# Attention phase: preparation of the neighbourhood bias tables moved to another engine, and normalisation of the differential heads folded into their later RMS norm

A Trainium2 kernel in raw Bass, reviewed for correctness before it was run.

## The reference

~~~python
import math
import numpy as np
import jax
import jax.numpy as jnp
from jax import lax
D_MODEL = 1024
BATCH = 1
SEQ = 512
DEPTH = 2
GRID_W = 64
CTX_LEN = 256
EPS = 1e-6
A_HEADS = 4
A_QK_DIM = 64
A_V_DIM = 2 * A_QK_DIM
B_HEADS = 8
B_HEAD_DIM = 64
A_Q_W = A_HEADS * 2 * A_QK_DIM
A_V_W = A_HEADS * A_V_DIM
B_W = B_HEADS * B_HEAD_DIM
ATTN_SPLITS = [A_Q_W, 2 * A_Q_W, 2 * A_Q_W + A_V_W, 2 * A_Q_W + A_V_W + B_W, 2 * A_Q_W + A_V_W + 2 * B_W]
ATTN_IN_W = 2 * A_Q_W + A_V_W + 3 * B_W
ATTN_OUT_W = A_V_W + B_W
Q_BLOCK = 128
NA_ROWS = 8
NA_COLS = 16
ROPE_BASE = 10000.0
CHUNK = 128
C_GROUPS = 8
C_WIDTH = D_MODEL
C_GROUP_W = C_WIDTH // C_GROUPS
PEER_HEADS = 8
N_KEYS = 128
N_EXPERTS = N_KEYS * N_KEYS
PEER_KEY_DIM = 256
PEER_HALF = PEER_KEY_DIM // 2
PEER_TOPK = 16
PEER_BLOCK = 128
N_ATTN_LAYERS = (DEPTH + 1) // 2
N_CHUNK_LAYERS = DEPTH // 2
kernel_name = "hybrid_diffattn_natten_chunkgmlp_peer_prefix"
def rms_norm(x):
    xf = x.astype(jnp.float32)
    y = xf * lax.rsqrt(jnp.mean(xf * xf, axis=-1, keepdims=True) + EPS)
    return y.astype(x.dtype)
def layer_norm(x, g, b):
    xf = x.astype(jnp.float32)
    mu = jnp.mean(xf, axis=-1, keepdims=True)
    var = jnp.mean(jnp.square(xf - mu), axis=-1, keepdims=True)
    return ((xf - mu) * lax.rsqrt(var + EPS)).astype(x.dtype) * g + b
def modulate(h, shift, scale):
    return rms_norm(h) * (1 + scale) + shift
def adaln(cond, w_mod, b_mod):
    return jnp.split(jax.nn.silu(cond) @ w_mod + b_mod, 6, axis=-1)
def axial_rope_tables(n_tokens, dim):
    axis_dim = dim // 2
    inv_freq = 1.0 / (ROPE_BASE ** (jnp.arange(0, axis_dim, 2, dtype=jnp.float32) / axis_dim))
    t = jnp.arange(n_tokens)
    row = (t // GRID_W).astype(jnp.float32)
    col = (t % GRID_W).astype(jnp.float32)
    ang = jnp.stack([row[:, None] * inv_freq, col[:, None] * inv_freq], axis=1)
    return jnp.cos(ang), jnp.sin(ang)
def apply_axial_rope(x, cos, sin):
    shp = x.shape
    xr = x.reshape(shp[:-1] + (2, 2, shp[-1] // 4)).astype(jnp.float32)
    x1, x2 = xr[..., 0, :], xr[..., 1, :]
    out = jnp.stack([x1 * cos - x2 * sin, x2 * cos + x1 * sin], axis=-2)
    return out.reshape(shp).astype(x.dtype)
def split_heads_ab(z):
    b, n, _ = z.shape
    qa, ka, va, qb, kb, vb = jnp.split(z, ATTN_SPLITS, axis=-1)
    qa = qa.reshape(b, n, A_HEADS, 2, A_QK_DIM).transpose(0, 2, 3, 1, 4)
    ka = ka.reshape(b, n, A_HEADS, 2, A_QK_DIM).transpose(0, 2, 3, 1, 4)
    va = va.reshape(b, n, A_HEADS, A_V_DIM).transpose(0, 2, 1, 3)
    qb = qb.reshape(b, n, B_HEADS, B_HEAD_DIM).transpose(0, 2, 1, 3)
    kb = kb.reshape(b, n, B_HEADS, B_HEAD_DIM).transpose(0, 2, 1, 3)
    vb = vb.reshape(b, n, B_HEADS, B_HEAD_DIM).transpose(0, 2, 1, 3)
    return qa, ka, va, qb, kb, vb
def merge_heads_ab(oa, ob, w_out):
    b, _, n, _ = oa.shape
    oa = oa.transpose(0, 2, 1, 3).reshape(b, n, A_V_W)
    ob = ob.transpose(0, 2, 1, 3).reshape(b, n, B_W)
    return jnp.concatenate([oa, ob], axis=-1) @ w_out
def diff_attention(q, k, v, lam, lam_init, subln_g):
    b, h, _, nq, d = q.shape
    scale = d ** -0.5
    qb = jnp.moveaxis(q.reshape(b, h, 2, nq // Q_BLOCK, Q_BLOCK, d), 3, 0)
    def one_block(q_blk):
        s = jnp.einsum("bhmqd,bhmkd->bhmqk", q_blk, k).astype(jnp.float32) * scale
        p = jax.nn.softmax(s, axis=-1)
        a = p[:, :, 0] - lam * p[:, :, 1]
        return jnp.einsum("bhqk,bhkd->bhqd", a.astype(v.dtype), v)
    o = lax.map(one_block, qb)
    o = jnp.moveaxis(o, 0, 2).reshape(b, h, nq, 2 * d)
    return rms_norm(o) * subln_g * (1.0 - lam_init)
def neighbourhood_attention(q, k, v, k_ctx, v_ctx, rpb):
    b, h, n, d = q.shape
    rows = n // GRID_W
    wr = min(NA_ROWS, rows)
    nk = wr * NA_COLS
    scale = d ** -0.5
    qg = q.reshape(b, h, rows, GRID_W, d)
    kg = k.reshape(b, h, rows, GRID_W, d)
    vg = v.reshape(b, h, rows, GRID_W, d)
    cols = np.arange(GRID_W)
    col_start = np.clip(cols - NA_COLS // 2, 0, GRID_W - NA_COLS)
    col_idx = col_start[:, None] + np.arange(NA_COLS)[None, :]
    rpb_cols = rpb[:, :, col_idx - cols[:, None] + (NA_COLS - 1)]
    def one_row(r):
        r0 = jnp.clip(r - wr // 2, 0, rows - wr)
        k_nb = lax.dynamic_slice_in_dim(kg, r0, wr, axis=2)[:, :, :, col_idx]
        v_nb = lax.dynamic_slice_in_dim(vg, r0, wr, axis=2)[:, :, :, col_idx]
        q_r = lax.dynamic_index_in_dim(qg, r, axis=2, keepdims=False)
        bias = jnp.take(rpb_cols, r0 + jnp.arange(wr) - r + (NA_ROWS - 1), axis=1)
        s_loc = (jnp.einsum("bhqd,bhrqwd->bhqrw", q_r, k_nb).astype(jnp.float32) * scale
                 + jnp.transpose(bias, (0, 2, 1, 3)).astype(jnp.float32))
        s_ctx = jnp.einsum("bhqd,bhkd->bhqk", q_r, k_ctx).astype(jnp.float32) * scale
        s = jnp.concatenate([s_loc.reshape(b, h, GRID_W, nk), s_ctx], axis=-1)
        p = jax.nn.softmax(s, axis=-1).astype(v.dtype)
        p_loc = p[..., :nk].reshape(b, h, GRID_W, wr, NA_COLS)
        return (jnp.einsum("bhqrw,bhrqwd->bhqd", p_loc, v_nb)
                + jnp.einsum("bhqk,bhkd->bhqd", p[..., nk:], v_ctx))
    o = lax.map(one_row, jnp.arange(rows))
    return jnp.transpose(o, (1, 2, 0, 3, 4)).reshape(b, h, n, d)
def dense_attention(q, k, v):
    s = jnp.einsum("bhqd,bhkd->bhqk", q, k).astype(jnp.float32) * (q.shape[-1] ** -0.5)
    return jnp.einsum("bhqk,bhkd->bhqd", jax.nn.softmax(s, axis=-1).astype(v.dtype), v)
def mixer_diff_na(xl, xc, w_in, w_out, lam, lam_init, subln_g, rpb, need_ctx):
    qa_l, ka_l, va_l, qb_l, kb_l, vb_l = split_heads_ab(xl @ w_in)
    qa_c, ka_c, va_c, qb_c, kb_c, vb_c = split_heads_ab(xc @ w_in)
    cos, sin = axial_rope_tables(xl.shape[1], A_QK_DIM)
    qa_l = apply_axial_rope(qa_l, cos, sin)
    ka_l = apply_axial_rope(ka_l, cos, sin)
    ka_all = jnp.concatenate([ka_l, ka_c], axis=3)
    va_all = jnp.concatenate([va_l, va_c], axis=2)
    oa_l = diff_attention(qa_l, ka_all, va_all, lam, lam_init, subln_g)
    ob_l = neighbourhood_attention(qb_l, kb_l, vb_l, kb_c, vb_c, rpb)
    out_l = merge_heads_ab(oa_l, ob_l, w_out)
    if not need_ctx:
        return out_l, None
    oa_c = diff_attention(qa_c, ka_c, va_c, lam, lam_init, subln_g)
    ob_c = dense_attention(qb_c, kb_c, vb_c)
    return out_l, merge_heads_ab(oa_c, ob_c, w_out)
def chunk_spatial_gating(x, w_in, b_in, ln_g, ln_b, w_s, b_s, w_out):
    b, n, _ = x.shape
    z = jax.nn.gelu(x @ w_in + b_in)
    u, v = jnp.split(z, 2, axis=-1)
    v = layer_norm(v, ln_g, ln_b).reshape(b, n // CHUNK, CHUNK, C_GROUPS, C_GROUP_W)
    sv = jnp.einsum("gpq,bnqgc->bnpgc", w_s, v) + b_s.T[:, :, None]
    return (u * sv.reshape(b, n, C_WIDTH)) @ w_out
def peer(x, w_query, sub_keys, u_emb, v_emb):
    b, n, d = x.shape
    xt = x.reshape(b * n // PEER_BLOCK, PEER_BLOCK, d)
    def one_block(xb):
        q = (xb @ w_query).reshape(PEER_BLOCK, PEER_HEADS, 2, PEER_HALF)
        s = jnp.einsum("thpd,hpkd->thpk", q, sub_keys).astype(jnp.float32)
        s1, i1 = lax.top_k(s[:, :, 0], PEER_TOPK)
        s2, i2 = lax.top_k(s[:, :, 1], PEER_TOPK)
        cand = (s1[..., :, None] + s2[..., None, :]).reshape(PEER_BLOCK, PEER_HEADS, PEER_TOPK * PEER_TOPK)
        sc, flat = lax.top_k(cand, PEER_TOPK)
        e = (jnp.take_along_axis(i1, flat // PEER_TOPK, axis=-1) * N_KEYS
             + jnp.take_along_axis(i2, flat % PEER_TOPK, axis=-1))
        g = jax.nn.softmax(sc, axis=-1)
        a = jax.nn.gelu(jnp.einsum("thkd,td->thk", u_emb[e], xb).astype(jnp.float32))
        return jnp.einsum("thk,thkd->td", (g * a).astype(xb.dtype), v_emb[e])
    return lax.map(one_block, xt).reshape(b, n, d)
def setup_inputs(seed: int = 0) -> dict:
    key = jax.random.key(seed)
    ks = jax.random.split(key, 26)
    D = D_MODEL
    La, Lc = N_ATTN_LAYERS, N_CHUNK_LAYERS
    def nrm(k, shape, s):
        return jax.random.normal(k, shape, jnp.float32) * s
    return {
        "x": nrm(ks[0], (BATCH, SEQ, D), 1.0),
        "c": nrm(ks[1], (BATCH, D), 1.0),
        "ctx": nrm(ks[2], (BATCH, CTX_LEN, D), 1.0),
        "c_ctx": nrm(ks[3], (D,), 1.0),
        "w_mod": nrm(ks[4], (DEPTH, D, 6 * D), D ** -0.5),
        "b_mod": nrm(ks[5], (DEPTH, 6 * D), 0.02),
        "attn_w_in": nrm(ks[6], (La, D, ATTN_IN_W), D ** -0.5),
        "attn_w_out": nrm(ks[7], (La, ATTN_OUT_W, D), ATTN_OUT_W ** -0.5),
        "lambda_q1": nrm(ks[8], (La, A_QK_DIM), 0.1),
        "lambda_k1": nrm(ks[9], (La, A_QK_DIM), 0.1),
        "lambda_q2": nrm(ks[10], (La, A_QK_DIM), 0.1),
        "lambda_k2": nrm(ks[11], (La, A_QK_DIM), 0.1),
        "subln_g": 1.0 + nrm(ks[12], (La, A_V_DIM), 0.05),
        "na_rpb": nrm(ks[13], (La, B_HEADS, 2 * NA_ROWS - 1, 2 * NA_COLS - 1), 0.5),
        "chunk_w_in": nrm(ks[14], (Lc, D, 2 * C_WIDTH), D ** -0.5),
        "chunk_b_in": nrm(ks[15], (Lc, 2 * C_WIDTH), 0.02),
        "chunk_ln_g": 1.0 + nrm(ks[16], (Lc, C_WIDTH), 0.05),
        "chunk_ln_b": nrm(ks[17], (Lc, C_WIDTH), 0.02),
        "chunk_w_s": nrm(ks[18], (Lc, C_GROUPS, CHUNK, CHUNK), CHUNK ** -0.5),
        "chunk_b_s": 1.0 + nrm(ks[19], (Lc, C_GROUPS, CHUNK), 0.05),
        "chunk_w_out": nrm(ks[20], (Lc, C_WIDTH, D), C_WIDTH ** -0.5),
        "peer_w_query": nrm(ks[21], (DEPTH, D, PEER_HEADS * PEER_KEY_DIM), D ** -0.5),
        "peer_sub_keys": nrm(ks[22], (DEPTH, PEER_HEADS, 2, N_KEYS, PEER_HALF), PEER_HALF ** -0.5),
        "peer_u": nrm(ks[23], (DEPTH, N_EXPERTS, D), D ** -0.5),
        "peer_v": nrm(ks[24], (DEPTH, N_EXPERTS, D), PEER_HEADS ** -0.5),
        "final_norm_g": 1.0 + nrm(ks[25], (D,), 0.05),
    }
def reference(x, c, ctx, c_ctx, w_mod, b_mod, attn_w_in, attn_w_out, lambda_q1, lambda_k1,
              lambda_q2, lambda_k2, subln_g, na_rpb, chunk_w_in, chunk_b_in, chunk_ln_g, chunk_ln_b,
              chunk_w_s, chunk_b_s, chunk_w_out, peer_w_query, peer_sub_keys, peer_u, peer_v,
              final_norm_g):
    h, hc = x, ctx
    for i in range(DEPTH):
        is_attn = i % 2 == 0
        need_ctx = any(j % 2 == 0 for j in range(i + 1, DEPTH))
        sh1, sc1, g1, sh2, sc2, g2 = [m[:, None, :] for m in adaln(c, w_mod[i], b_mod[i])]
        if is_attn or need_ctx:
            csh1, csc1, cg1, csh2, csc2, cg2 = adaln(c_ctx, w_mod[i], b_mod[i])
        if is_attn:
            a = i // 2
            lam_init = 0.8 - 0.6 * math.exp(-0.3 * i)
            lam = (jnp.exp(jnp.sum(lambda_q1[a] * lambda_k1[a]).astype(jnp.float32))
                   - jnp.exp(jnp.sum(lambda_q2[a] * lambda_k2[a]).astype(jnp.float32)) + lam_init)
            out_l, out_c = mixer_diff_na(modulate(h, sh1, sc1), modulate(hc, csh1, csc1),
                                         attn_w_in[a], attn_w_out[a], lam, lam_init, subln_g[a],
                                         na_rpb[a], need_ctx)
        else:
            m = i // 2
            cw = (chunk_w_in[m], chunk_b_in[m], chunk_ln_g[m], chunk_ln_b[m], chunk_w_s[m], chunk_b_s[m], chunk_w_out[m])
            out_l = chunk_spatial_gating(modulate(h, sh1, sc1), *cw)
            out_c = chunk_spatial_gating(modulate(hc, csh1, csc1), *cw) if need_ctx else None
        h = h + g1 * out_l
        h = h + g2 * peer(modulate(h, sh2, sc2), peer_w_query[i], peer_sub_keys[i], peer_u[i], peer_v[i])
        if need_ctx:
            hc = hc + cg1 * out_c
            hc = hc + cg2 * peer(modulate(hc, csh2, csc2), peer_w_query[i], peer_sub_keys[i], peer_u[i], peer_v[i])
    return rms_norm(h) * final_norm_g
_drawn_inputs = setup_inputs
def setup_inputs(seed=0):
    import zlib
    import numpy as np
    out = dict(_drawn_inputs(seed))
    spreads = {}
    factors = {'lambda_k1': 5.891, 'lambda_q2': 6.397, 'chunk_b_in': 3.39, 'chunk_ln_b': 4.607}
    for name, (base, spread) in spreads.items():
        noise = np.random.default_rng([zlib.crc32(name.encode()), seed]).standard_normal(out[name].shape)
        drawn = base * np.exp(spread * noise) if base else spread * noise
        out[name] = jnp.asarray(drawn.astype(out[name].dtype))
    for name, factor in factors.items():
        out[name] = (out[name] * factor).astype(out[name].dtype)
    return out
~~~

## The kernel before

This version passed the check below.

Parts that the change does not touch are left out, as marked.

~~~python
import math
from contextlib import ExitStack
import numpy as np
import concourse.bass as bass
from concourse import mybir
F32 = mybir.dt.float32
F32R = mybir.dt.float32r
BF16 = mybir.dt.bfloat16
F16 = mybir.dt.float16
U32 = mybir.dt.uint32
ACT = mybir.ActivationFunctionType
ALU = mybir.AluOpType
AX = mybir.AxisListType.X
P = 128
D = 1024
KT = D // P
T = 512
TT = T // P
TC = 256
TK = T + TC
KK = TK // P
CW = 512
NMOD = 6 * D // CW
GRID_W = 64
NA_ROWS, NA_COLS = 8, 16
HA, HB, DH = 4, 8, 64
QK_SCALE = DH ** -0.5
LAM_INIT = 0.8 - 0.6 * math.exp(-0.3 * 0)
EPS = 1e-6
PH, NKEY, TOPK = 8, 128, 16
HP = 2 * PH
NE = NKEY * NKEY
DEPTH = 2
NEG = -3.0e38
MASKED = -1.0e30
RING = 3
PARTS = 4
TOK = 8
NB = P // TOK
NT = NE // P
NG = NKEY // 2
CHT = 32
TD = T - P
RD = TT - 1
NCHT = TD // CHT
NGRP = 8
HOTS_AT = 56
REST_AT = HOTS_AT + 1
EXP_AT = {13: 0, 25: 1, 37: 2, 49: 3}
TURN_AT = {40: 1, 51: 2, 53: 3}
LEAD = 112
NPK = PH * TOPK
SUM_AT = 8
NVROW = 4
NVRAW = 5
GPIECE = 2
NHI = NKEY // TOPK
GSCALE = float(2 ** 15)
FULL, SHORT = 4, 4
NCAND = FULL * TOPK + (TOPK - FULL) * SHORT
BASE = 17408
# ... lines 62 to 72 left out
def backbone(nc, a, out):
    with ExitStack() as ctx:
        def sb(name, kib, shape, dt=F32):
            return nc.alloc_sbuf_tensor_at(name, shape, dt, offset=BASE + int(kib * 1024))
        def sem(name):
            return ctx.enter_context(nc.semaphore(name))
# ... lines 79 to 185 left out
        S = sb("S", 108, [P, HP, TT, NKEY])
# ... lines 187 to 217 left out
        G_dram = nc.dram_tensor("G_scratch", (DEPTH, NCHT, P, NKEY, CHT), F32, kind="Internal").ap()
        act_dram = [nc.dram_tensor(f"act_scratch{layer}", (NT, P, T), F32, kind="Internal").ap()
                    for layer in range(DEPTH)]
        ps = ctx.enter_context(nc.psum_tensor("ps", [P, 8, T], F32))
# ... lines 222 to 225 left out
        o_bank = ps[:, 7, 0:P]
        osums = ps[:, 7, P:P + HA * TT]
        NIN, NOUT, NQ, NGI = 6, 2, 4, 4
        chunks = ([("attn_in", 0, c) for c in range(NIN)] + [("attn_out", 0, c) for c in range(NOUT)]
                  + [("query", 0, c) for c in range(NQ)] + [("gate_in", 0, c) for c in range(NGI)]
                  + [("gate_out", 0, c) for c in range(NOUT)] + [("query", 1, c) for c in range(NQ)])
        W_IN = 0
        W_OUT = NIN
        W_Q0 = W_OUT + NOUT
        W_GIN = W_Q0 + NQ
        W_GOUT = W_GIN + NGI
        W_Q = [W_Q0, W_GOUT + NOUT]
        NFIRST = 2 * D // CW
        NCH = DEPTH * NMOD
# ... lines 240 to 250 left out
        IN_BANKS = 6
# ... lines 252 to 299 left out
        ROPE_AT = {KT + 1 + 4 * r: r for r in range(2 * HA)}
# ... lines 301 to 312 left out
        FIRST_ORDER = (2, 3, 0, 1)
# ... lines 314 to 330 left out
        rspread_mm = sem("rspread_mm")
        oms_ready = sem("oms_ready")
        spread_ready = sem("spread_ready")
        spread_mm = sem("spread_mm")
        orms_ready = sem("orms_ready")
        var_ready = sem("var_ready")
        std_ready = sem("std_ready")
        rinv_ready = sem("rinv_ready")
        x_scaled = sem("x_scaled")
        x_ready = sem("x_ready")
        proj_mm = sem("proj_mm")
        proj_out = sem("proj_out")
        rope_raw = sem("rope_raw")
        rope_mm = sem("rope_mm")
        rope_out = sem("rope_out")
        bias_in = [sem(f"bias_in{n}") for n in range(2)]
        score_mm = sem("score_mm")
        nmax_ready = sem("nmax_ready")
        exp_done = sem("exp_done")
        probs_ready = sem("probs_ready")
        probsT_mm = sem("probsT_mm")
        probsT_ready = sem("probsT_ready")
        av_mm = sem("av_mm")
        o_out = sem("o_out")
        osq_ready = sem("osq_ready")
        osum_mm = sem("osum_mm")
        o_normed = sem("o_normed")
        h_mm = sem("h_mm")
        h_added = sem("h_added")
        q_mm = sem("q_mm")
        q_out = sem("q_out")
        keys_in = sem("keys_in")
        score_done = sem("score_done")
        S_ready = sem("S_ready")
        gate_logits = sem("gate_logits")
        gate_exp = sem("gate_exp")
        pick_ready = sem("pick_ready")
        pickT_out = sem("pickT_out")
        bias_used = sem("bias_used")
        bank_shared = sem("bank_shared")
        H_step = sem("H_step")
        pickT_mm = sem("pickT_mm")
        hot_ready = sem("hot_ready")
        G_mm = sem("G_mm")
        G_out = sem("G_out")
        G_stored = [sem(f"G_stored{n}") for n in range(2)]
        act_done = sem("act_done")
        idx_ready = sem("idx_ready")
        picked_in = [sem(f"picked_in{h}") for h in range(PH)]
        vrow_in = [sem(f"vrow_in{n}") for n in range(NVROW)]
        acc_done = sem("acc_done")
        H_hi = sem("H_hi")
        act_stored = [sem(f"act_stored{n}") for n in range(2)]
        act_in = [sem(f"act_in{n}") for n in range(4)]
        mix_hi = sem("mix_hi")
        mix_split = sem("mix_split")
        mix_used = sem("mix_used")
        o_hi = sem("o_hi")
        o_split = sem("o_split")
        y_hi = sem("y_hi")
        y_split = sem("y_split")
        x_split = sem("x_split")
        xin_split = sem("xin_split")
        in_hi = sem("in_hi")
        in_split = sem("in_split")
        in_used = sem("in_used")
        U_in = [sem(f"U_in{n}") for n in range(3)]
        V_in = [sem(f"V_in{n}") for n in range(NVRAW)]
        G_in = [sem(f"G_in{n}") for n in range(2)]
        U_hi = sem("U_hi")
        U_split = sem("U_split")
        U_rest = sem("U_rest")
        V_hi = sem("V_hi")
# ... lines 404 to 424 left out
        SOON = NP1 + PARTS
        PART_AT = {m: -1 if m < SOON else 1 + (m - SOON) * (NIN * KT - 4) // (PARTS * NCH - SOON)
                   for m in range(NP1, PARTS * NCH)}
        MOD_AT = {i: min(max(PART_AT[PARTS * i + PARTS - 1] + 3, 2), NIN * KT - 1) for i in range(NFIRST, NCH)}
        units = []
        for h in range(HA):
            for qt in range(TT):
                units.append(("diff", h, qt))
        for h in range(HB // 2):
            for qt in range(TT):
                units.append(("near", h, qt))
        NU = len(units)
        HEAD_END = HA * TT
        K_ORDER = [HA, 0, 1, HA + 1, 2, 3, HA + 2, HA + 3]
        SPLIT_AT = {22: 2, 24: 1, 26: 2, 28: 1, 30: 1}
        MEAN_AT, ROOT_AT, INV_AT = HEAD_END + 1, HEAD_END + 2, HEAD_END + 3
        NORM_AT = {20: 0, 22: 1, 24: 2, 26: 3}
        def maps(u):
            return 1 if units[u][0] == "diff" else 2
        def pieces(u):
            return ((0, 4), (4, KK)) if maps(u) == 1 else ((0, 4), (4, 8), (8, 2 * KK))
# ... lines 446 to 448 left out
        NORMS = [(hT, T, xm, 0, sh1, sc1, 0), (ctxT, TC, xc, 0, sh1, sc1, 1), (hT, T, xm, 0, sh2, sc2, 0),
                 (hT, T, xm, 1, sh1, sc1, 0), (hT, T, xm, 1, sh2, sc2, 0), (hT, T, xm, None, None, None, 0)]
        PAIRS = (0, 2, 4)
        SUMMED = (0, 2, 4, 6, 7)
        def squares(n, k):
            return sq8[n % 2][k][:, :] if n >= 2 else sq0[:, k % 2, 0:NORMS[n][1]]
        RINV = [rinv, rinvc, rinv, rinv, rinv, rinv]
        NORM_BANK = [6, 6, 0, 2, 0, 2]
        SPLIT_AS = {0: (xinhi, xinlo), 1: (xchi, xclo), 2: (xhi, xlo), 3: (ghi, glo), 4: (xhi, xlo)}
        MIX = [(W_OUT, h_mm, 4), (W_OUT + 1, h_mm, KT), (W_GIN, v_mm, TT), (W_GIN + 1, v_mm, 2 * TT),
# ... lines 459 to 468 left out
        NW = HP + NT
# ... lines 470 to 476 left out
        R_BANK = 6
# ... lines 478 to 505 left out
        def _(sp):
# ... lines 507 to 550 left out
            for h in range(HB // 2):
# ... lines 552 to 555 left out
                sp.dma_start(btab[h % 2][:, :, :, :], a["btab"][2 * h:2 * h + 2].rearrange("h p s k -> p h s k")
                             ).then_inc(bias_in[h % 2], 16)
            sp.wait_ge(mix_used, 1)
            load_chunk(W_Q0 + 2)
# ... lines 560 to 653 left out
        def _(act_e):
# ... lines 655 to 730 left out
            act_e.wait_ge(lam_sum, 1)
            nc.scalar.activation(lamv[:, 2:4], lamv[:, 0:2], ACT.Exp).then_inc(lam_exp, 1)
            def exps(u, m):
                j = 2 * u + m
# ... lines 735 to 737 left out
                nc.scalar.activation(Ebuf[:, j % 4, :], scores_of(u)[:, m, :], ACT.Exp, bias=nmx[:, j:j + 1],
                                     scale=QK_SCALE, accum_out=zs[:, j:j + 1]).then_inc(exp_done, 1)
            def probsT_out(u, n):
                b0, b1 = pieces(u)[n]
# ... lines 742 to 754 left out
            def split_rows(n):
                for k in K_ORDER[n:n + 1]:
                    if k < HA:
                        act_e.wait_ge(o_normed, k + 1)
                    else:
                        act_e.wait_ge(o_out, HEAD_END + (k - HA + 1) * TT)
                    nc.scalar.copy(ohi[:, k, :], oT[:, k, :]).then_inc(o_hi, 1)
            exps(0, 0)
            exps(0, 1)
            for u in range(NU + 1):
# ... lines 765 to 776 left out
                if u == ROOT_AT:
                    act_e.wait_ge(oms_ready, 1)
                    nc.scalar.activation(oms[:, 1, :], oms[:, 0, :], ACT.Sqrt).then_inc(orms_ready, 1)
                for _ in range(SPLIT_AT.get(u, 0)):
                    split_rows(done_rows)
                    done_rows += 1
                if u == NU - 3:
                    act_e.wait_ge(av_mm, HEAD_END)
                    split_mix(0, 4)
            split_rows(KT - 1)
# ... lines 787 to 912 left out
        def _(pe):
# ... lines 914 to 1032 left out
            def av(u):
# ... lines 1034 to 1036 left out
                if u == MEAN_AT - 1:
                    pe.wait_ge(oms_ready, 1)
                if u + 1 in NORM_AT:
                    pe.wait_ge(o_normed, NORM_AT[u + 1] + 1)
# ... lines 1041 to 1241 left out
            peer_dense(1)
        @block.gpsimd
        def _(pool):
            def mix_rest(i0, i1):
                for i in range(i0, i1):
                    pool.wait_ge(mix_hi, i + 1)
                    n = mix_slot(i)
                    nc.gpsimd.tensor_tensor(ring_lo[n][:, mix_row(i), :], ring[n][:, mix_row(i), :],
                                            mixhi_of(i)[:, :].bitcast(F32), ALU.subtract).then_inc(mix_split, 1)
            def pair(n, k):
                pool.wait_ge(sq_ready, n * KT + k + 2)
                nc.gpsimd.tensor_tensor(squares(n, k), squares(n, k), squares(n, k + 1), ALU.add
                                        ).then_inc(sq_paired, 1)
            def peer_rests(layer):
                pair(2 * layer + 2, 0)
                for n in range(HP):
                    if n == NQ1:
                        pair(2 * layer + 2, 2)
                        pair(2 * layer + 2, 4)
                    pool.wait_ge(U_hi, layer * NW + n + 1)
                    slot, cols = query_tile(layer, n)
                    nc.gpsimd.tensor_tensor(ring_lo[slot][:, :, cols], ring[slot][:, :, cols],
                                            qhi_of(layer, n)[:, :, :].bitcast(F32), ALU.subtract
                                            ).then_inc(U_split, 1)
                for m in range(REST_AT):
                    pool.wait_ge(U_hi, layer * NW + HP + m + 1)
                    slot, cols = pair_of(m)
                    nc.gpsimd.tensor_tensor(Ulo[slot][:, :, cols], Uraw[slot][:, :, cols],
                                            Uhi[(HP + m) % 3][:, :, :].bitcast(F32),
                                            ALU.subtract).then_inc(U_split, 1)
            def peer_rows(layer):
                def gather_act(p):
                    nc.gpsimd.indirect_dma_start(
                        picked[:, :, :].rearrange("p h k -> p (h k)")[:, p:p + 1], None,
                        act_dram[layer].rearrange("m p (t o) -> (m p t) o", o=1),
                        bass.IndirectOffsetOnAxis(ap=aidx[:, p:p + 1], axis=0)).then_inc(picked_in[p // TOPK], 16)
                def gather_V(p):
                    if p >= NVROW:
                        pool.wait_ge(acc_done, layer * NPK + p - NVROW + 1)
                    nc.gpsimd.indirect_dma_start(
                        vrow[p % NVROW][:, :], None, a["V"].rearrange("l g h p d -> (l g h p) d"),
                        bass.IndirectOffsetOnAxis(ap=eidx[:, p:p + 1], axis=0)).then_inc(vrow_in[p % NVROW], 16)
                pool.wait_ge(idx_ready, layer + 1)
                pool.wait_ge(up_mm, (layer + 1) * NT)
                for n in range(2):
                    pool.wait_ge(act_stored[n], 16 * (layer + 1) * NT // 2)
                for p in range(TOPK):
                    gather_act(p)
                for p in range(NPK):
                    gather_V(p)
                    if p + TOPK < NPK:
                        gather_act(p + TOPK)
                for k in PAIRS:
                    pair(2 * layer + 3, k)
            mix_rest(0, 2 * KT)
            peer_rests(0)
            peer_rows(0)
            mix_rest(2 * KT, 6 * KT + 4)
            for k in range(KT):
                pool.wait_ge(y_hi, k + 1)
                nc.gpsimd.tensor_tensor(ylo[:, k, :], yT[:, k, :], yhi[:, k, :].bitcast(F32),
                                        ALU.subtract).then_inc(y_split, 1)
            mix_rest(6 * KT + 4, 8 * KT)
            peer_rests(1)
            peer_rows(1)
        @block.vector
        def _(dve):
            step = Chain(dve, dve_step)
            def modulation(layer, n0, n1, who):
                first = layer == 0 and n1 <= g1
                dve.wait_ge(mod_mm, NCH if not first else 2 if n0 == sc1 else NFIRST)
                col = 2 * 6 * KT * layer
                bank = first_bank(n0 // 4) if first else ps[:, 7, :]
                sums = bank[:, col + 2 * n0:col + 2 * n1].rearrange("p (n w) -> p n w", w=2)[:, :, 0:who]
                step(nc.vector.scalar_tensor_tensor(
                    out=mods[:, layer, n0:n1, 0:who], in0=sums, scalar=1.0 if first else float(D),
                    in1=bmod[:, layer, n0:n1].unsqueeze(2).to_broadcast([P, n1 - n0, who]),
                    op0=ALU.mult, op1=ALU.add))
                for sc in (sc1, sc2):
                    if n0 <= sc < n1:
                        step(nc.vector.tensor_scalar(mods[:, layer, sc:sc + KT, 0:who],
                                                     mods[:, layer, sc:sc + KT, 0:who], 1.0, None, ALU.add))
            def norm(n):
                stats(n)
                scaled(n)
            def stats(n):
                width, inv = NORMS[n][1], RINV[n]
                if n >= 2:
                    dve.wait_ge(sq_summed, (n - 1) * len(SUMMED))
                    nc.vector.tensor_scalar(roots[:, 0, :], ps[:, NORM_BANK[n], 0:TT], EPS, 1.0 / (D * D),
                                            ALU.add, ALU.mult).then_inc(ms_ready, 1)
                    dve.wait_ge(rms_ready, n + 1)
                    step(nc.vector.reciprocal(roots[:, 1, :], roots[:, 0, :]))
                    nc.vector.tensor_tensor(rdiag[:, :, :], roots[:, 1, :].unsqueeze(2).to_broadcast([P, TT, P]),
                                            ident[:, :].unsqueeze(1).to_broadcast([P, TT, P]), ALU.mult
                                            ).then_inc(rdiag_ready, 1)
                    return
                dve.wait_ge(sq_used, (n + 1) * KT)
                nc.vector.tensor_scalar(inv[:, 0:width], ps[:, NORM_BANK[n], 0:width], EPS, None, ALU.add
                                        ).then_inc(ms_ready, 1)
                dve.wait_ge(rms_ready, n + 1)
                nc.vector.reciprocal(inv[:, 0:width], inv[:, 0:width]).then_inc(rinv_ready, 1)
            def rest_of_x(n, k, done=xin_split):
                _, _, dst, layer, sh, _, who = NORMS[n]
                hi, lo = SPLIT_AS[n]
                dve.wait_ge(x_ready, n * KT + k + 1)
                nc.vector.scalar_tensor_tensor(out=lo[:, k, :], in0=dst[:, k, :],
                                               scalar=mods[:, layer, sh + k, who:who + 1],
                                               in1=hi[:, k, :].bitcast(F32), op0=ALU.add, op1=ALU.subtract
                                               ).then_inc(done, 1)
            def scaled(n):
# ... lines 1353 to 1368 left out
            def sum_part(m):
# ... lines 1370 to 1376 left out
                for k in range(rows):
# ... lines 1378 to 1380 left out
                    else:
                        ins = nc.vector.scalar_tensor_tensor(out=macc[:, i % 2, :], in0=w, scalar=c,
                                                             in1=macc[:, i % 2, :], op0=ALU.mult, op1=ALU.add)
                    if k < rows - 1:
                        step(ins)
# ... lines 1386 to 1399 left out
                rest_of_in(i)
            for m in range(NP1, SOON):
                sum_part(m)
            modulation(0, sh1, sc1, 2)
            dve.sem_inc(mod_ready, 1)
            for k in range(KT):
                rest_of_x(0, k)
            dve.wait_ge(tab_in, 16 * 12)
            step(nc.vector.tensor_tensor(lamtmp[:, :, :], lamin[:, 0:4:2, :], lamin[:, 1:4:2, :], ALU.mult))
            step(nc.vector.tensor_reduce(lamv[:, 0:2], lamtmp[:, :, :], AX, ALU.add))
            nc.vector.tensor_scalar(subg8[:, :], sublg[:, :], (1.0 - LAM_INIT) * D, None, ALU.mult
                                    ).then_inc(lam_sum, 1)
            for i in range(NIN * KT):
                if i + 4 < NIN * KT:
                    rest_of_in(i + 4)
                if i == 1:
                    for k in range(KT):
                        rest_of_x(1, k)
                for m in range(SOON, PARTS * NCH):
                    if PART_AT[m] == i:
                        sum_part(m)
                if i - 1 in ROPE_AT:
                    rope = ROPE_AT[i - 1]
                    dve.wait_ge(rope_mm, rope + 1)
                    step(nc.vector.tensor_tensor(ropetmp[:, :], ps[:, IN_BANKS, :], sinT[:, :], ALU.mult))
                    step(nc.vector.tensor_tensor(ropes[rope], ropes[rope], cosT[:, :], ALU.mult))
                    nc.vector.tensor_tensor(ropes[rope], ropes[rope], ropetmp[:, :], ALU.add).then_inc(rope_out, 1)
            modulation(0, g1, 6 * KT, 1)
            modulation(1, 0, 6 * KT, 1)
            dve.wait_ge(rope_out, 2 * HA)
            dve.wait_ge(lam_exp, 1)
            step(nc.vector.tensor_tensor(lamv[:, 4:5], lamv[:, 3:4], lamv[:, 2:3], ALU.subtract))
            step(nc.vector.tensor_scalar(lamv[:, 5:6], lamv[:, 4:5], -LAM_INIT, None, ALU.add))
            step(nc.vector.tensor_scalar(mask[:, :], mask[:, :], 1.0 / QK_SCALE, None, ALU.mult))
            def maxima(u):
                kind, h, qt = units[u]
                j = 2 * u
                if kind == "near" and qt == 0:
                    dve.wait_ge(bias_in[h % 2], 16 * (h // 2 + 1))
                    table = btab[h % 2][:, :, :, :].rearrange("p h s k -> p (h s) k")
                    step(nc.vector.scalar_tensor_tensor(out=table, in0=table, scalar=1.0 / QK_SCALE,
                                                        in1=mask[:, :].unsqueeze(1).to_broadcast([P, 32, GRID_W]),
                                                        op0=ALU.mult, op1=ALU.add))
                dve.wait_ge(score_mm, u + 1)
                if kind == "diff":
                    step(nc.vector.tensor_reduce(mx[:, j:j + 2], scores_of(u), AX, ALU.max))
                else:
                    step(nc.vector.tensor_reduce(mxc[:, u % 2, :], scores_of(u)[:, :, T:TK], AX, ALU.max))
                    row = NA_ROWS - 1 - 2 * qt
                    for m in range(2):
                        near = scores_of(u)[:, m, 0:T]
                        last = nc.vector.tensor_tensor_reduce(
                            out=near, in0=near,
                            in1=btab[h % 2][:, m, row:row + NA_ROWS, :].rearrange("p r c -> p (r c)"),
                            scale=1.0, scalar=mxc[:, u % 2, m:m + 1], op0=ALU.add, op1=ALU.max,
                            accum_out=mx[:, j + m:j + m + 1])
                    step(last)
                    if qt == TT - 1:
                        dve.sem_inc(bias_used, 1)
                nc.vector.tensor_scalar(nmx[:, j:j + 2], mx[:, j:j + 2], -QK_SCALE, None,
                                        ALU.mult).then_inc(nmax_ready, 1)
            def probabilities(u):
                kind, h, qt = units[u]
                j = 2 * u
                dve.wait_ge(exp_done, j + 2)
                step(nc.vector.reciprocal(rz[:, j:j + 2], zs[:, j:j + 2]))
                at_least(dve, probsT_mm, turned_before(u - 1))
                if kind == "diff":
                    to = Abuf[u % 2][:, 0:TK]
                    step(nc.vector.tensor_tensor(nlr[:, u:u + 1], rz[:, j + 1:j + 2], lamv[:, 5:6], ALU.mult))
                    step(nc.vector.tensor_scalar(to, Ebuf[:, (j + 1) % 4, :], nlr[:, u:u + 1], None, ALU.mult))
                    last = nc.vector.scalar_tensor_tensor(out=to, in0=Ebuf[:, j % 4, :], scalar=rz[:, j:j + 1],
                                                          in1=to, op0=ALU.mult, op1=ALU.add)
                else:
                    for m in range(2):
                        last = nc.vector.tensor_scalar(Abuf[u % 2][:, m * TK:(m + 1) * TK], Ebuf[:, (j + m) % 4, :],
                                                       rz[:, j + m:j + m + 1], None, ALU.mult)
                last.then_inc(probs_ready, 1)
            def mean_squares():
                dve.wait_ge(osum_mm, HEAD_END)
                nc.vector.tensor_scalar(oms[:, 0, :], osums, float(D // P), EPS, ALU.mult, ALU.add
                                        ).then_inc(oms_ready, 1)
            def spread(h):
                roots = oms[:, 0, h * TT:(h + 1) * TT].unsqueeze(2).to_broadcast([P, TT, P])
                nc.vector.tensor_tensor(rspread[:, :].rearrange("p (r t) -> p r t", r=TT), roots,
                                        ident[:, :].unsqueeze(1).to_broadcast([P, TT, P]), ALU.mult
                                        ).then_inc(spread_ready, 1)
            def normed(h):
                dve.wait_ge(spread_mm, h + 1)
                nc.vector.scalar_tensor_tensor(out=oT[:, h, :], in0=oT[:, h, :], scalar=subg8[:, :],
                                               in1=ps[:, 7, :], op0=ALU.mult, op1=ALU.mult).then_inc(o_normed, 1)
            def rest_of_rows(n):
                k = K_ORDER[n]
                dve.wait_ge(o_hi, n + 1)
                nc.vector.tensor_tensor(olo[:, k, :], oT[:, k, :], ohi[:, k, :].bitcast(F32),
                                        ALU.subtract).then_inc(o_split, 1)
            done_rows = 0
            maxima(0)
            maxima(1)
            for u in range(NU):
                probabilities(u)
                if u == MEAN_AT:
                    mean_squares()
                if u == INV_AT:
                    dve.wait_ge(orms_ready, 1)
                    step(nc.vector.reciprocal(oms[:, 0, :], oms[:, 1, :]))
                    spread(0)
                if u in NORM_AT:
                    normed(NORM_AT[u])
                    if NORM_AT[u] + 1 < HA:
                        spread(NORM_AT[u] + 1)
                for _ in range(SPLIT_AT.get(u - 1, 0)):
                    rest_of_rows(done_rows)
                    done_rows += 1
                if u + 2 < NU:
                    maxima(u + 2)
            rest_of_rows(KT - 1)
            def add_projection(layer):
                for f in range(KT):
                    dve.wait_ge(h_mm, layer * KT + f + 1)
                    nc.vector.scalar_tensor_tensor(out=hT[:, f, :], in0=ps[:, f, :],
                                                   scalar=mods[:, layer, g1 + f, 0:1], in1=hT[:, f, :],
                                                   op0=ALU.mult, op1=ALU.add).then_inc(h_added, 1)
                dve.wait_ge(h_added, (layer + 1) * KT)
            def carry_wait():
                nc.vector.memset(carrier[:, :], 0.0)
            def peer_route(layer):
                def picks(r):
                    chosen = pick[r]
                    carry_wait()
                    def top16(rows, vals, ids, src):
                        for i in rows:
                            last = nc.vector.max(vals(i)[:, 0:8], src(i))
                        step(last)
                        carry_wait()
                        for i in rows:
                            last = nc.vector.max_index(ids(i)[:, 0:8], vals(i)[:, 0:8], src(i))
                        step(last)
                        carry_wait()
                        for i in rows:
                            last = nc.vector.match_replace(src(i), vals(i)[:, 0:8], src(i), NEG)
                        step(last)
                        carry_wait()
                        for i in rows:
                            last = nc.vector.max(vals(i)[:, 8:16], src(i))
                        step(last)
                        carry_wait()
                        for i in rows:
                            last = nc.vector.max_index(ids(i)[:, 8:16], vals(i)[:, 8:16], src(i))
                        step(last)
                    top16(range(HP), lambda i: topv[:, i // 2, i % 2, :], lambda i: topi[:, i // 2, i % 2, :],
                          lambda i: S[:, i, r, :])
                    for a0, a1, nb in ((0, FULL, TOPK), (FULL, TOPK, SHORT)):
                        shape = [P, PH, a1 - a0, nb]
                        c0 = 0 if a0 == 0 else FULL * TOPK
                        last = nc.vector.tensor_tensor(
                            cand[:, 0, :, c0:c0 + (a1 - a0) * nb].rearrange("p h (a b) -> p h a b", b=nb),
                            topv[:, :, 0, a0:a1].unsqueeze(3).to_broadcast(shape),
                            topv[:, :, 1, 0:nb].unsqueeze(2).to_broadcast(shape), ALU.add)
                    step(last)
                    carry_wait()
                    top16(range(PH), lambda i: candv[:, i, :], lambda i: candi[:, i, :],
# ... lines 1562 to 1565 left out
                    step(nc.vector.scalar_tensor_tensor(
                        out=rank[:, 0, :, :], in0=shifted[:, 1, :, :], scalar=float(FULL - FULL * TOPK // SHORT),
                        in1=shifted[:, 0, :, :], op0=ALU.add, op1=ALU.max))
                    step(nc.vector.tensor_scalar(rank[:, 1, :, :], rank[:, 0, :, :], float(SHORT),
                                                 float(FULL * (TOPK - SHORT)), ALU.mult, ALU.add))
                    step(nc.vector.scalar_tensor_tensor(
                        out=rank[:, 1, :, :], in0=rank[:, 0, :, :], scalar=float(TOPK), in1=rank[:, 1, :, :],
                        op0=ALU.mult, op1=ALU.min))
                    step(nc.vector.tensor_tensor(rank[:, 1, :, :], candi[:, :, :], rank[:, 1, :, :], ALU.subtract))
                    shape = [P, PH, TOPK, TOPK]
                    for half, keys in enumerate((key1[:, :, :], chosen[:, 2, :, :])):
                        step(nc.vector.tensor_tensor(eq[:, :, :, :],
                                                     iota16[:, :].unsqueeze(1).unsqueeze(1).to_broadcast(shape),
                                                     rank[:, half, :, :].unsqueeze(3).to_broadcast(shape),
                                                     ALU.is_equal))
                        step(nc.vector.tensor_tensor(eq[:, :, :, :], eq[:, :, :, :],
                                                     topi[:, :, half, :].unsqueeze(2).to_broadcast(shape), ALU.mult))
                        step(nc.vector.tensor_reduce(keys, eq[:, :, :, :], AX, ALU.add))
                    nc.vector.tensor_tensor(chosen[:, 3, :, :], candv[:, :, :],
                                            candv[:, :, 0:1].to_broadcast([P, PH, TOPK]), ALU.subtract
                                            ).then_inc(gate_logits, 1)
                    if r == 0:
                        step(nc.vector.scalar_tensor_tensor(out=key1[:, :, :], in0=key1[:, :, :], scalar=float(NKEY),
                                                            in1=chosen[:, 2, :, :], op0=ALU.mult, op1=ALU.add))
                        nc.vector.tensor_scalar(eidx[:, :].rearrange("p (h k) -> p h k", h=PH), key1[:, :, :],
                                                float(layer * NE), None, ALU.add)
                        nc.vector.tensor_scalar(aidx[:, :].rearrange("p (h k) -> p h k", h=PH), key1[:, :, :],
                                                float(T), row_no[:, 0:1], ALU.mult, ALU.add).then_inc(idx_ready, 1)
                        return
                    step(nc.vector.tensor_copy(key1u[:, 0, :, :], key1[:, :, :]))
# ... lines 1596 to 1599 left out
                def weights(r):
                    chosen = pick[r]
                    dve.wait_ge(gate_exp, layer * TT + r + 1)
                    step(nc.vector.tensor_reduce(zsum[:, 0, :], chosen[:, 3, :, :], AX, ALU.add))
                    step(nc.vector.reciprocal(zsum[:, 1, :], zsum[:, 0, :]))
                    nc.vector.tensor_tensor(chosen[:, 3, :, :], chosen[:, 3, :, :],
                                            zsum[:, 1, :].unsqueeze(2).to_broadcast([P, PH, TOPK]), ALU.mult
                                            ).then_inc(pick_ready, 1)
                def turned(r):
# ... lines 1609 to 1617 left out
                def one_hots(r):
# ... lines 1619 to 1627 left out
                    for half in range(2):
                        cols = slice(half * P // 2, (half + 1) * P // 2)
                        at_least(dve, hot_ready, tile * NB + half * NB // 2)
                        nc.vector.tensor_tensor(hot_lo[:, :, :],
                                                iota16[:, :].unsqueeze(1).to_broadcast([P, P // 2, TOPK]),
                                                pickT[r][:, 1, cols].unsqueeze(2).to_broadcast([P, P // 2, TOPK]),
                                                ALU.is_equal)
                        shape = [P, P // 2, NHI]
                        step(nc.vector.tensor_tensor(hot_at[:, :, :], iota8[:, :].unsqueeze(1).to_broadcast(shape),
                                                     pickT[r][:, 0, cols].unsqueeze(2).to_broadcast(shape),
                                                     ALU.is_equal))
# ... lines 1639 to 1644 left out
                        for q in range(NB // 2):
# ... lines 1646 to 1656 left out
                            for w in range(2):
                                last = nc.vector.tensor_tensor(
                                    Ahot[b % 3][:, w, :, :].rearrange("p t (a b) -> p t a b", b=TOPK),
                                    hot_hi[:, w, t0:t0 + TOK, :].unsqueeze(3).to_broadcast(shape),
                                    hot_lo[:, t0:t0 + TOK, :].unsqueeze(2).to_broadcast(shape), ALU.mult)
                            last.then_inc(hot_ready, 1)
                dve.wait_ge(S_ready, (layer + 1) * HP)
                if layer == 0:
# ... lines 1665 to 1682 left out
            def peer_dense(layer):
# ... lines 1684 to 1733 left out
                for d in range(KT):
                    dve.wait_ge(dn_last, layer * KT + d + 1)
                    nc.vector.scalar_tensor_tensor(out=hT[:, d, :], in0=down_bank(d),
                                                   scalar=mods[:, layer, g2 + d, 0:1], in1=hT[:, d, :],
                                                   op0=ALU.mult, op1=ALU.add).then_inc(dn_added, 1)
                dve.wait_ge(dn_added, (layer + 1) * KT)
            add_projection(0)
# ... lines 1741 to 1754 left out
            step(last)
            nc.vector.tensor_scalar(rstd[:, 0, :], bnag[:, :, 1], EPS, None, ALU.add).then_inc(var_ready, 1)
            dve.wait_ge(std_ready, 1)
            step(nc.vector.reciprocal(rstd[:, 1, :], rstd[:, 0, :]))
            for tt in range(TT):
                row = vsb[:, tt, :]
                step(nc.vector.tensor_scalar(row, row, bnag[:, tt, 0:1], rstd[:, 1, tt:tt + 1], ALU.subtract, ALU.mult))
                step(nc.vector.tensor_tensor(row, row, lng[:, :], ALU.mult))
                nc.vector.tensor_tensor(row, row, lnb[:, :], ALU.add).then_inc(v_normed, 1)
            dve.wait_ge(u_gelu, KT)
            for g in range(KT):
# ... lines 1766 to 1777 left out
def constants():
# ... lines 1779 to 1792 left out
    return {
        "ones": np.full((P, P), 1.0 / D, f), "ident": np.eye(P, dtype=f),
        "iota": np.tile(np.arange(P, dtype=f), (P, 1)), "iota16": np.tile(np.arange(TOPK, dtype=f), (P, 1)),
        "iota8": np.tile(np.arange(0, NKEY, TOPK, dtype=f), (P, 1)),
# ... lines 1797 to 1802 left out
def layout(i):
# ... lines 1804 to 1808 left out
    U = i["peer_u"].reshape(DEPTH, NG, 2 * P, KT, P)
# ... lines 1810 to 1828 left out
def kernel(**inputs):
# ... lines 1830 to 1833 left out
    for name, v in layout({k: np.asarray(v) for k, v in inputs.items()}).items():
        v = np.ascontiguousarray(v)
        arrays[f"in_{name}"] = v
        aps[name] = nc.dram_tensor(f"in_{name}", v.shape, mybir.dt.from_np(v.dtype), kind="ExternalInput").ap()
    out = nc.dram_tensor("out_T", (D, T), F32, kind="ExternalOutput").ap()
# ... lines 1839 to 1842 left out
~~~

## The change

The change takes work off the Vector engine in the attention phase. The scaling and masking of each neighbourhood bias table moves to GpSimd, which is idle then, as a multiply followed by an add, with new semaphores around them. The differential heads no longer divide by their first softmax sum: the combined row is kept as E0 plus E1 times -lambda·z0/z1, which is z0 times the old row. The sub-layer RMS norm cancels that factor exactly once its epsilon is multiplied by z0 squared.

~~~diff
--- before.py
+++ after.py
@@ -366,8 +366,11 @@
         gate_exp = sem("gate_exp")
         pick_ready = sem("pick_ready")
         pickT_out = sem("pickT_out")
         bias_used = sem("bias_used")
+        bias_ready = sem("bias_ready")
+        bias_scaled = sem("bias_scaled")
+        mask_ready = sem("mask_ready")
         bank_shared = sem("bank_shared")
         H_step = sem("H_step")
         pickT_mm = sem("pickT_mm")
         hot_ready = sem("hot_ready")
@@ -1292,8 +1295,16 @@
                     if p + TOPK < NPK:
                         gather_act(p + TOPK)
                 for k in PAIRS:
                     pair(2 * layer + 3, k)
+            pool.wait_ge(mask_ready, 1)
+            for h in range(HB // 2):
+                pool.wait_ge(bias_in[h % 2], 16 * (h // 2 + 1))
+                table = btab[h % 2][:, :, :, :].rearrange("p h s k -> p (h s) k")
+                nc.gpsimd.tensor_scalar(table, table, 1.0 / QK_SCALE, None, ALU.mult).then_inc(bias_scaled, 1)
+                pool.wait_ge(bias_scaled, h + 1)
+                nc.gpsimd.tensor_tensor(table, table, mask[:, :].unsqueeze(1).to_broadcast([P, 32, GRID_W]),
+                                        ALU.add).then_inc(bias_ready, 1)
             mix_rest(0, 2 * KT)
             peer_rests(0)
             peer_rows(0)
             mix_rest(2 * KT, 6 * KT + 4)
@@ -1429,18 +1440,14 @@
             dve.wait_ge(rope_out, 2 * HA)
             dve.wait_ge(lam_exp, 1)
             step(nc.vector.tensor_tensor(lamv[:, 4:5], lamv[:, 3:4], lamv[:, 2:3], ALU.subtract))
             step(nc.vector.tensor_scalar(lamv[:, 5:6], lamv[:, 4:5], -LAM_INIT, None, ALU.add))
-            step(nc.vector.tensor_scalar(mask[:, :], mask[:, :], 1.0 / QK_SCALE, None, ALU.mult))
+            nc.vector.tensor_scalar(mask[:, :], mask[:, :], 1.0 / QK_SCALE, None, ALU.mult).then_inc(mask_ready, 1)
             def maxima(u):
                 kind, h, qt = units[u]
                 j = 2 * u
                 if kind == "near" and qt == 0:
-                    dve.wait_ge(bias_in[h % 2], 16 * (h // 2 + 1))
-                    table = btab[h % 2][:, :, :, :].rearrange("p h s k -> p (h s) k")
-                    step(nc.vector.scalar_tensor_tensor(out=table, in0=table, scalar=1.0 / QK_SCALE,
-                                                        in1=mask[:, :].unsqueeze(1).to_broadcast([P, 32, GRID_W]),
-                                                        op0=ALU.mult, op1=ALU.add))
+                    dve.wait_ge(bias_ready, h + 1)
                 dve.wait_ge(score_mm, u + 1)
                 if kind == "diff":
                     step(nc.vector.tensor_reduce(mx[:, j:j + 2], scores_of(u), AX, ALU.max))
                 else:
@@ -1461,25 +1468,32 @@
             def probabilities(u):
                 kind, h, qt = units[u]
                 j = 2 * u
                 dve.wait_ge(exp_done, j + 2)
-                step(nc.vector.reciprocal(rz[:, j:j + 2], zs[:, j:j + 2]))
+                if kind == "diff":
+                    step(nc.vector.reciprocal(rz[:, j + 1:j + 2], zs[:, j + 1:j + 2]))
+                    step(nc.vector.scalar_tensor_tensor(out=nlr[:, u:u + 1], in0=rz[:, j + 1:j + 2],
+                                                        scalar=zs[:, j:j + 1], in1=lamv[:, 5:6],
+                                                        op0=ALU.mult, op1=ALU.mult))
+                else:
+                    step(nc.vector.reciprocal(rz[:, j:j + 2], zs[:, j:j + 2]))
                 at_least(dve, probsT_mm, turned_before(u - 1))
                 if kind == "diff":
                     to = Abuf[u % 2][:, 0:TK]
-                    step(nc.vector.tensor_tensor(nlr[:, u:u + 1], rz[:, j + 1:j + 2], lamv[:, 5:6], ALU.mult))
-                    step(nc.vector.tensor_scalar(to, Ebuf[:, (j + 1) % 4, :], nlr[:, u:u + 1], None, ALU.mult))
-                    last = nc.vector.scalar_tensor_tensor(out=to, in0=Ebuf[:, j % 4, :], scalar=rz[:, j:j + 1],
-                                                          in1=to, op0=ALU.mult, op1=ALU.add)
+                    last = nc.vector.scalar_tensor_tensor(out=to, in0=Ebuf[:, (j + 1) % 4, :], scalar=nlr[:, u:u + 1],
+                                                          in1=Ebuf[:, j % 4, :], op0=ALU.mult, op1=ALU.add)
                 else:
                     for m in range(2):
                         last = nc.vector.tensor_scalar(Abuf[u % 2][:, m * TK:(m + 1) * TK], Ebuf[:, (j + m) % 4, :],
                                                        rz[:, j + m:j + m + 1], None, ALU.mult)
                 last.then_inc(probs_ready, 1)
             def mean_squares():
                 dve.wait_ge(osum_mm, HEAD_END)
-                nc.vector.tensor_scalar(oms[:, 0, :], osums, float(D // P), EPS, ALU.mult, ALU.add
-                                        ).then_inc(oms_ready, 1)
+                z0 = zs[:, 0:2 * HEAD_END:2]
+                step(nc.vector.scalar_tensor_tensor(out=oms[:, 1, :], in0=z0, scalar=EPS, in1=z0,
+                                                    op0=ALU.mult, op1=ALU.mult))
+                nc.vector.scalar_tensor_tensor(out=oms[:, 0, :], in0=osums, scalar=float(D // P), in1=oms[:, 1, :],
+                                               op0=ALU.mult, op1=ALU.add).then_inc(oms_ready, 1)
             def spread(h):
                 roots = oms[:, 0, h * TT:(h + 1) * TT].unsqueeze(2).to_broadcast([P, TT, P])
                 nc.vector.tensor_tensor(rspread[:, :].rearrange("p (r t) -> p r t", r=TT), roots,
                                         ident[:, :].unsqueeze(1).to_broadcast([P, TT, P]), ALU.mult
~~~

## The check

The check is the build for the chip, then a run in the instruction-level simulator with its race detector on. The run must end, and the outputs must be finite and agree with the reference within bounds. The ways it can end:

A. it passes
B. a data race: two accesses to the same memory (SBUF, PSUM or DRAM) that nothing orders, a PSUM bank conflict among them
C. a semaphore race: a wait that different increments can meet, or an increment or clear that is not ordered with a wait and can change what the wait sees
D. deadlock or hang: instructions wait on each other for ever, whether the build finds the cycle, the simulator stops, or the run times out
E. NaN or inf turns up in an output or on the way
F. wrong values: finite, but they differ from the reference by more than the check allows
G. a read of memory that was never written or still holds another tile's data, or an access out of bounds
H. the build refuses the kernel: no space, an operand or instruction that the hardware rules do not allow, or a check of the builder such as low-precision accumulation
I. the chip stops the program with an error

## The review, before the run

**Bias tables, `btab[h % 2]`.** SP's DMA writes a table, Pool now rewrites it twice, and DVE reads it in `tensor_tensor_reduce`.
- Pool waits `bias_in[h % 2]` for `16 * (h // 2 + 1)`: 16, 16, 32, 32 for h = 0..3, the values DVE used before.
- The two Pool instructions are separated by `pool.wait_ge(bias_scaled, h + 1)`. The same-engine read-after-write is therefore ordered.
- DVE waits `bias_ready` for h + 1 at qt 0, and Pool increments it once per h, four in all.
- The second use of a slot goes DVE reads, `bias_used`, SP DMA, `bias_in`, Pool. SP's wait is in omitted lines the change does not touch. Pool's write for h is behind `bias_ready`, DVE and `bias_used`, so the new DMA is ordered after it.

**`mask`.** DVE scales it with `then_inc(mask_ready, 1)` in place of a `step`. No later DVE code shown reads it, and Pool waits for it first. Pool's last read comes before `bias_ready` reaches 4, so anything ordered after DVE's unit 28 is still ordered after that read.

**Deadlock.** Pool now stays in the bias loop well into attention.
- The h = 2 table needs `bias_used` 1. That comes from `maxima(19)`, issued in trip 17, and `maxima(24)` consumes the table in trip 22.
- The h = 3 table needs `bias_used` 2. That comes from `maxima(23)` in trip 21, and `maxima(28)` consumes the table in trip 26.
- Pool's old first job, `mix_rest`, needs `mix_hi`, which `split_mix(0, 4)` starts only at `NU - 3` = 29. Nothing before that waited on Pool.
- DVE's path to `mask_ready` waits on `mod_mm`, `rope_out` and `lam_exp`, none of which Pool feeds. No cycle appears.

**Differential row.** `lamv[:, 5:6]` holds -lambda. `nlr` is rz1·z0·(-lambda), and the row is E1·nlr + E0, which is z0·(p0 - lambda·p1).
- `exp_done` at j + 2 covers both `zs` columns. Each dependent pair has a `step` between.
- `Abuf` is still written only after `at_least(dve, probsT_mm, turned_before(u - 1))`.
- `Ebuf` is released by `probs_ready` on the single instruction that reads both slots.
- `rz[:, j]` is no longer written for differential units. The visible code has no other reader.

**`mean_squares`.** `zs[:, 0:2 * HEAD_END:2]` is 16 columns, with column u = h·TT + qt. `spread` takes `oms[:, 0, h * TT:(h + 1) * TT]`, so that is also the order of `osums`, and partitions are query tokens in both.
- The new value is 8·osums + EPS·z0², exactly z0² times the old one, so the norm cancels z0.
- It runs in trip 17, when `exp_done` has covered every column it reads. ACT's later writes go to higher columns.
- `oms[:, 1, :]` is now scratch for DVE. ACT overwrites it only after `oms_ready`, which the reading instruction posts.
- `osums` is the only PSUM input. PE still holds unit 16's `av` behind `oms_ready`, so bank 7 is protected as before.

**Range and numerics.** The row maximum is subtracted, so z0 lies between 1 and 768. In float32 the squares and EPS·z0² stay far from overflow. Relative rounding hardly changes, and `table * 8 + mask * 8` gives the old table. The remaining numerical risk is a near-tie in the later top-16 choice, or a narrow buffer for the squared outputs in omitted lines.

**Builder.** GpSimd touches only SBUF here. The broadcast shape `[P, 32, GRID_W]` is the one DVE used. Three semaphores are added; the Trainium skill's overview page gives 256 on the core, of which some are reserved, and the declarations shown suggest roughly 150.

**Least trust.** The factor z0 now reaches `oT` and its squares through omitted ACT and PE lines. Any consumer there that expected normalised rows would give wrong values. The only visible use of `oT` for these heads before normalisation is `normed`, which cancels the factor.

Chances: A 88%, B 3%, C 1%, D 2%, E 1%, F 3%, G 0.5%, H 1%, I 0.5%.

Forecast: A

## The result

The version passed the check. It also gave the right result on a Trainium2 chip.

## An earlier try

An earlier version of this change was refused by the build:

~~~text
ValueError: I-26425: Engine Pool is invalid for TensorScalarPtr instruction. Must be DVE. A scalar_tensor_tensor runs only on the Vector engine (DVE), and the compiler refuses the program. Use nc.vector.scalar_tensor_tensor
  line 1851, in kernel: backbone(nc, aps, out)
  line 1245, in backbone: @block.gpsimd
  line 1302, in _: nc.gpsimd.scalar_tensor_tensor(out=table, in0=table, scalar=1.0 / QK_SCALE,
~~~

From that version to this one:

~~~diff
--- before.py
+++ after.py
@@ -362,18 +362,19 @@
         keys_in = sem("keys_in")
         score_done = sem("score_done")
         S_ready = sem("S_ready")
         gate_logits = sem("gate_logits")
         gate_exp = sem("gate_exp")
         pick_ready = sem("pick_ready")
         pickT_out = sem("pickT_out")
         bias_used = sem("bias_used")
         bias_ready = sem("bias_ready")
+        bias_scaled = sem("bias_scaled")
         mask_ready = sem("mask_ready")
         bank_shared = sem("bank_shared")
         H_step = sem("H_step")
         pickT_mm = sem("pickT_mm")
         hot_ready = sem("hot_ready")
         G_mm = sem("G_mm")
         G_out = sem("G_out")
         G_stored = [sem(f"G_stored{n}") for n in range(2)]
         act_done = sem("act_done")
@@ -1293,21 +1294,22 @@
                     gather_V(p)
                     if p + TOPK < NPK:
                         gather_act(p + TOPK)
                 for k in PAIRS:
                     pair(2 * layer + 3, k)
             pool.wait_ge(mask_ready, 1)
             for h in range(HB // 2):
                 pool.wait_ge(bias_in[h % 2], 16 * (h // 2 + 1))
                 table = btab[h % 2][:, :, :, :].rearrange("p h s k -> p (h s) k")
-                nc.gpsimd.scalar_tensor_tensor(out=table, in0=table, scalar=1.0 / QK_SCALE,
-                                               in1=mask[:, :].unsqueeze(1).to_broadcast([P, 32, GRID_W]),
-                                               op0=ALU.mult, op1=ALU.add).then_inc(bias_ready, 1)
+                nc.gpsimd.tensor_scalar(table, table, 1.0 / QK_SCALE, None, ALU.mult).then_inc(bias_scaled, 1)
+                pool.wait_ge(bias_scaled, h + 1)
+                nc.gpsimd.tensor_tensor(table, table, mask[:, :].unsqueeze(1).to_broadcast([P, 32, GRID_W]),
+                                        ALU.add).then_inc(bias_ready, 1)
             mix_rest(0, 2 * KT)
             peer_rests(0)
             peer_rows(0)
             mix_rest(2 * KT, 6 * KT + 4)
             for k in range(KT):
                 pool.wait_ge(y_hi, k + 1)
                 nc.gpsimd.tensor_tensor(ylo[:, k, :], yT[:, k, :], yhi[:, k, :].bitcast(F32),
                                         ALU.subtract).then_inc(y_split, 1)
             mix_rest(6 * KT + 4, 8 * KT)
~~~

## Which parts matter

Each of these was run through the same check:

- the change without its part at lines 1296 to 1296 (from `mix_rest(0, 2 * KT)`) of the kernel before: deadlocked ("DeadlockException: Deadlock detected! / simulate(): machine quiescent with 17 timeline(s) still parked — deadlock: /   core 0 I-26424: parked on SemWait { wait: SyncWait { sync_type: semaphore, id: 206, ant_name: Some("mix_hi"), wait_mode: sem_ge_imm, wait_value: Some(1), wait_reg: None }, receive_overhead_ns: 35 }")
- the change without its part at lines 1438 to 1442 (from `dve.wait_ge(bias_in[h % 2], 16 * (h // 2 + 1))`) of the kernel before: failed with a data race ("RaceCondition: Single-core race (core 0) / READ(btab0_124) without proper synchronization with prior op WRITE(btab0_124) which is Pool instruction #7, but this READ is only synchronized with Pool instructions through #4. / Prior Instruction I-26427 :  PL TensorTensor wait:S[bias_scaled]>=1 out=[dt.float32@btab0_124_set:[[2048, 128], [1, 2048]]] in=[dt.float32@btab0_124_set:[[2048, 128], [1, 2048]], dt.float32@mask_121_set:[[64, 128], [0, 32], [1, 64]]] op=AluOpType.add  update:S[bias_ready]++1")

## Why

**Table handover.** Each bias table now has three users in turn: SP's DMA, two Pool instructions, then DVE's `tensor_tensor_reduce`. Pool enters on `pool.wait_ge(bias_in[h % 2], 16 * (h // 2 + 1))` and DVE on `dve.wait_ge(bias_ready, h + 1)`. Only Pool's add increments `bias_ready`, once per h, so the value h + 1 means table h is scaled and masked.

The run that kept DVE's old block decides this. That block waits only on `bias_in`, which covers the DMA and not Pool. The detector reported a READ of `btab0_124` not synchronised with Pool's `TensorTensor` write. The message does not name the reader. The restored DVE instruction on `table` fits, since nothing there waits on `bias_ready`. That variant would also scale and mask the table a second time.

**The same engine twice.** The earlier try used one `nc.gpsimd.scalar_tensor_tensor`, and the build refused it: that instruction runs only on DVE. Splitting it made the add depend on the multiply, hence `pool.wait_ge(bias_scaled, h + 1)`, with one increment per h. Leaving that wait out was not run. The split does not change the values, because `1.0 / QK_SCALE` is 8, a power of two, so the multiply is exact and only the add rounds.

**Place of the loop.** In Pool's code order the loop stands before `mix_rest(0, 2 * KT)`. In DVE's order, `maxima(16)` is issued in trip 14 and waits for `bias_ready` 1. In ACT's order, `split_mix(0, 4)` comes at `u == NU - 3`, trip 29, after the exponentials of unit 16, which need that unit's maxima.

The run without the loop deadlocked, and the one wait printed is `mix_hi` at 1, Pool's first wait in that variant. The rest of the chain is read from the code, with ACT's wait for the maxima in omitted lines: Pool waits on ACT, ACT on DVE, and DVE on a `bias_ready` that nobody posts. Moving the loop behind `mix_rest` would close the same cycle with Pool as the holder; not run.

**Slots used again.** Table h = 2 needs `bias_used` 1, which DVE posts in `maxima(19)`, trip 17. It is consumed by `maxima(24)`, trip 22. Pool's later write therefore follows DVE's last read of the slot by way of the new DMA. SP's wait stands in omitted lines; the race detector accepted the whole.

**Unnormalised rows.** `nlr` is rz1 · z0 · (-lambda), so the row E1 · nlr + E0 equals z0 · (p0 - lambda · p1). `mean_squares` forms 8 · osums + EPS · z0², which is z0² times the old value. After the square root and reciprocal, `normed` divides by z0 exactly once.

The columns must match: `zs[:, 0:2 * HEAD_END:2]` picks j = 2u for u = 0..15, and `spread` indexes the result by h · TT + qt, the same order. Reading the sixteen columns `zs[:, 0:HEAD_END]` instead would mix z0 with z1 and spoil the epsilon term only. Dropping `scalar=zs[:, j:j + 1]` would unbalance the two softmaxes and change the result directly. Neither was run.

**Scratch use of `oms[:, 1, :]`.** DVE writes it, reads it after a `step`, and posts `oms_ready` on the reader. ACT overwrites it only after `act_e.wait_ge(oms_ready, 1)`.

**Not settled.** No run isolates the differential part, and an unscaled EPS might have been too small an error for the check to see. How many of the other parked timelines belong to the chain above is not printed.

## On a chip

The version also gave the right result on a Trainium2 chip, so nothing about the values of that run is left open by the simulator pass. What is not shown is time: the Trainium skill's page on SBUF says a Vector instruction with two SBUF inputs and a GpSimd instruction that reads SBUF exclude each other on a shared port, so the moved table work may stall DVE; nothing shown measures it.

## The review in hindsight

The forecast was right. The deciding step was the deadlock paragraph, which put `mix_hi` at trip 29 and found that nothing before that waited on Pool in the old kernel. The run without the loop parked Pool on that very semaphore. The counts of `bias_in` and `bias_ready` were also worked out with numbers, and the z0 algebra was written out; for `bias_scaled` the review quoted the wait without counting its increments.

There is one real flaw. The builder paragraph checked that GpSimd touches only SBUF and that the broadcast shape was already in use, but it did not ask whether GpSimd may run the instructions at all. The earlier try was refused for exactly that. For `tensor_tensor` the old Pool code gives examples; for `nc.gpsimd.tensor_scalar` the code shown gives none, and the 1% on H had no line behind it for that instruction.

## What to carry to other kernels

When work moves to another engine, first check that the engine may run that instruction: a fused multiply-add that DVE accepts was refused on Pool. Then move every consumer's wait from the data's arrival to the new engine's completion, since a wait kept on the DMA became a race. Finally, place the moved work in the new engine's order ahead of any wait that depends on its result; the run without the producer parked Pool on a semaphore that comes only after the consumer.
